# A change to a kernel

A Trainium2 kernel in Tile. Each change is traced through the code before it is run; then its result is given, and at the end why.

## The inputs

From the reference program:

~~~python
D_MODEL = 1024
BATCH = 1
SEQ = 1024
DEPTH = 2
N_MIXERS = 4
ROPE_THETA = 500000.0
Q_BLOCK = 128
LN_EPS = 1e-5
RMS_EPS = 1e-6
MAX_POS_OFFSET = 4096
DIFF_HEADS = 8
DIFF_HEAD_DIM = 64
FOX_HEADS = 16
FOX_HEAD_DIM = 64
MLA_HEADS = 16
MLA_NOPE = 64
MLA_ROPE = 32
MLA_V = 64
MLA_Q_RANK = 384
MLA_KV_RANK = 256
MOBA_HEADS = 16
MOBA_HEAD_DIM = 64
MOBA_BLOCK = 256
MOBA_TOPK = 3
MOBA_Q_CHUNK = 32
PARTIAL_ROT = 64 // 4
D_FF = 2816
CONV_WIDTH = 3
DEEPNORM_ALPHA = (2 * DEPTH) ** 0.25
DEEPNORM_BETA = (8 * DEPTH) ** -0.25
kernel_name = 'hybrid_interleaved_diff_fox_mla_moba_convffn'
~~~

The reference program's inputs, by name, type and shape:

~~~text
x: float32 [1, 1024, 1024]
positions: int32 [1, 1024]
diff_w_qkv: float32 [1, 1024, 3072]
diff_lambda_q1: float32 [1, 64]
diff_lambda_k1: float32 [1, 64]
diff_lambda_q2: float32 [1, 64]
diff_lambda_k2: float32 [1, 64]
diff_subln_g: float32 [1, 128]
diff_w_o: float32 [1, 1024, 1024]
fox_w_in: float32 [1, 1024, 3088]
fox_b_f: float32 [1, 16]
fox_w_o: float32 [1, 1024, 1024]
mla_w_down: float32 [0, 1024, 672]
mla_q_norm_g: float32 [0, 384]
mla_kv_norm_g: float32 [0, 256]
mla_w_uq: float32 [0, 384, 1536]
mla_w_ukv: float32 [0, 256, 2048]
mla_w_o: float32 [0, 1024, 1024]
moba_w_qkv: float32 [0, 1024, 3072]
moba_w_o: float32 [0, 1024, 1024]
ffn_w_in: float32 [2, 1024, 5632]
ffn_conv_w: float32 [2, 3, 2816]
ffn_conv_b: float32 [2, 2816]
ffn_w_out: float32 [2, 2816, 1024]
ln1_g: float32 [2, 1024]
ln1_b: float32 [2, 1024]
ln2_g: float32 [2, 1024]
ln2_b: float32 [2, 1024]
~~~

## The kernel

This version passes the check below. Parts that the changes do not touch are left out, as marked.

~~~python
import math
from contextlib import ExitStack
from functools import partial
import numpy as np
import concourse.bass as bass
from concourse import mybir
F32 = mybir.dt.float32
F32R = mybir.dt.float32r
BF16 = mybir.dt.bfloat16
I32 = mybir.dt.int32
AF = mybir.ActivationFunctionType
ALU = mybir.AluOpType
AX = mybir.AxisListType
PSUM = bass.MemoryType.PSUM
DRAM = bass.MemoryType.DRAM
P = 128
S = 1024
D = 1024
KT = D // P
NP = 8
FF = 2816
NF = FF // P
DH = 64
ALPHA = math.sqrt(2.0)
LN_EPS = 1e-5
RMS_EPS = 1e-6
LAM_INIT = 0.2
BIG = 3.0e38
ROPE_THETA = 500000.0
AHEAD = 6
EARLY = 8
D_EV, D_ROT, D_CUT, D_TV = 1, (9, 10), ((14, 14), (18, 20)), 1
D_V = 5, 9
LAG, VLAG, W_C = 1, 0, 2
FL = 1
TR = ((0, 1), (2, 3, 4), (5, 6, 7), ())
PIN = 1
PSF, PSN, PN17 = (0,), 3, 0
PN1, PN2, PN3 = 256, 0, 256
PF = (0, 0, 0, 0)
S2, S3 = 1, 1
M7, G4 = 15, 5
T_ST, N_R, N_A = 2, 4, 6
X0_A, X0_B, X1 = 1, 2.5, 14
W_V, FRAC = 1, 0
POOL_SUMS = (1, 2, 5, 6, 7)
class Trunk:
    def __init__(self, ctx, tc, ins, out):
        self.tc, self.nc = tc, tc.nc
        self.i, self.out = ins, out
        pool = lambda **k: ctx.enter_context(tc.tile_pool(**k))
        self.cp = pool(name="const", bufs=1)
        self.xp = pool(name="act", bufs=16)
        self.wp = pool(name="wgt", bufs=3)
        self.qp = pool(name="qkv", bufs=7)
        self.tp = pool(name="tmp", bufs=4)
        self.pp = pool(name="prob", bufs=5)
        self.tt = pool(name="probT", bufs=3)
        self.lp = pool(name="bcast", bufs=2)
        self.sp = pool(name="small", bufs=8)
        self.ps = pool(name="psS", bufs=2, space=PSUM)
        self.pm = pool(name="psM", bufs=4, space=PSUM)
        self.dr = pool(name="scr", bufs=1, space=DRAM)
        self.nid = 0
    def nm(self, s):
        self.nid += 1
        return f"{s}_{self.nid}"
    def small(self, w=1, tag="sm", bufs=8):
        return self.sp.tile([P, w], F32, tag=f"{tag}{w}", name=self.nm(tag), bufs=bufs)
    def tmp(self, dt=F32, pool=None, tag="t", **k):
        return (pool or self.tp).tile([P, 1024], dt, tag=tag, name=self.nm(tag), **k)
    def split(self, hi, lo, src, scale=None):
        nc = self.nc
        nc.scalar.activation(hi, src, AF.Copy, scale=1.0 if scale is None else scale)
        if scale is None:
            nc.vector.tensor_tensor(lo, src, hi.bitcast(F32), op=ALU.subtract)
        else:
            nc.vector.scalar_tensor_tensor(
                lo, src, scale, hi.bitcast(F32), op0=ALU.mult, op1=ALU.subtract)
    def mm3(self, out, wh, wl, xh, xl, start, stop, onto=False):
        mm = partial(self.nc.tensor.matmul, skip_group_check=onto)
        mm(out, wh, xh, start=start, stop=False)
        mm(out, wh, xl, start=False, stop=False)
        mm(out, wl, xh, start=False, stop=stop)
    def weight(self, src):
        return self.cut(self.fetch(src))
    def fetch(self, src):
        st = self.wp.tile([P, 1024], F32, tag="wst", name=self.nm("wst"), bufs=2)
        self.nc.sync.dma_start(st, src)
        return st
    def cut(self, st, alt=None):
        if alt:
            wh, wl = alt
        else:
            wh = self.wp.tile([P, 1024], F32R, tag="wh", name=self.nm("wh"))
            wl = self.wp.tile([P, 1024], F32R, tag="wl", name=self.nm("wl"))
        self.split(wh, wl, st)
        return wh, wl
    def consts(self):
        nc, cp, i = self.nc, self.cp, self.i
        self.ident = cp.tile([P, P], F32, name="ident")
        nc.sync.dma_start(self.ident, i["ident"])
        mask = self.spare()[:, :P]
        nc.sync.dma_start(mask, i["mask"])
        self.mask = cp.tile([P, S], BF16, name="mask")
        nc.gpsimd.memset(self.mask[:, :S - P], 0.0)
        nc.vector.tensor_scalar(self.mask[:, S - P:], mask, -1.0, None, op0=ALU.mult)
        self.qz = [[cp.tile([P, P], F32R, name=f"qz{h}{b}") for b in range(2)] for h in range(2)]
        for h in range(2):
            for t in self.qz[h]:
                nc.gpsimd.memset(t[64 - 64 * h:128 - 64 * h, :].bitcast(F32), 0.0)
        self.nz = [0, 0]
        self.ones = cp.tile([P, P], F32, name="ones")
        nc.vector.memset(self.ones, 1.0)
        self.cw, self.cb = [], []
        for l in range(2):
            cw = cp.tile([P, NF, 3], F32, name=f"cw{l}")
            cb = cp.tile([P, NF], F32, name=f"cb{l}")
            nc.sync.dma_start(cw, i["cw"][l])
            nc.sync.dma_start(cb, i["cb"][l])
            self.cw.append(cw)
            self.cb.append(cb)
        self.eps_rms = cp.tile([P, 1], F32, name="eps_rms")
        nc.vector.memset(self.eps_rms, RMS_EPS)
        self.eps_ln = cp.tile([P, 1], F32, name="eps_ln")
        nc.vector.memset(self.eps_ln, LN_EPS)
        self.gsub = cp.tile([P, 1], F32, name="gsub")
        nc.sync.dma_start(self.gsub, i["subln"])
        nc.vector.tensor_scalar(self.gsub, self.gsub, (1.0 - LAM_INIT) * -0.5 / P, None, op0=ALU.mult)
    def lam(self):
        nc = self.nc
        lv = self.spare()[:, :4 * DH].rearrange("p (a d) -> p a d", a=4)
        nc.sync.dma_start(lv, self.i["lam"].broadcast_to([P, 4, DH]))
        d = self.cp.tile([P, 2], F32, name="lamd")
        for j in range(2):
            nc.vector.tensor_tensor(lv[:, 2 * j], lv[:, 2 * j], lv[:, 2 * j + 1], op=ALU.mult)
            nc.vector.tensor_reduce(d[:, j:j + 1], lv[:, 2 * j], axis=AX.X, op=ALU.add)
        nc.scalar.activation(d, d, AF.Exp)
        self.nlam = self.cp.tile([P, 1], F32, name="nlam")
        nc.vector.tensor_tensor(self.nlam, d[:, 1:2], d[:, 0:1], op=ALU.subtract)
        nc.vector.tensor_scalar(self.nlam, self.nlam, -LAM_INIT, None, op0=ALU.add)
    def spare(self, dt=F32):
        return self.qp.tile([P, 1024], dt, tag="q1", name=self.nm("sp"))
    def rope_angles(self):
        nc, q = self.nc, self.nc.gpsimd
        rot = self.rot = self.cp.tile([P, 2], F32, name="rot")
        q.dma_start(rot, self.i["rot"])
        pos = self.spare(I32)[:, :P]
        q.dma_start(pos, self.i["pos"])
        a = self.spare()
        ang, n, cos, sin = self.angles = [a[:, j * P:j * P + P] for j in range(4)]
        nc.vector.tensor_copy(ang, pos)
        nc.vector.tensor_scalar(ang, ang, rot[:, 0:1], None, op0=ALU.mult)
        magic = 1.5 * 2.0 ** 23
        nc.vector.tensor_scalar(n, ang, 1.0 / (2 * math.pi), magic, op0=ALU.mult, op1=ALU.add)
        nc.vector.tensor_scalar(n, n, -magic, None, op0=ALU.add)
        rest = 2 * math.pi
        for bits in (8, 19, 30, 60):
            part = math.floor(rest * 2.0 ** bits) / 2.0 ** bits if bits < 60 else rest
            rest -= part
            nc.vector.scalar_tensor_tensor(ang, n, -part, ang, op0=ALU.mult, op1=ALU.add)
        pi_f = float(np.nextafter(np.float32(math.pi), np.float32(0)))
        nc.vector.tensor_scalar(n, ang, math.pi / 2, None, op0=ALU.is_gt)
        nc.vector.tensor_scalar(cos, ang, math.pi / 2, None, op0=ALU.add)
        nc.vector.scalar_tensor_tensor(n, n, -2 * math.pi, cos, op0=ALU.mult, op1=ALU.add)
        nc.vector.tensor_scalar(n, n, pi_f, -pi_f, op0=ALU.min, op1=ALU.max)
        nc.vector.tensor_scalar(ang, ang, pi_f, -pi_f, op0=ALU.min, op1=ALU.max)
    def rope_tables(self):
        nc, q = self.nc, self.nc.gpsimd
        ang, n, cos, sin = self.angles
        nc.scalar.activation(cos, n, AF.Sin)
        nc.scalar.activation(sin, ang, AF.Sin)
        nc.vector.tensor_scalar(sin, sin, self.rot[:, 1:2], None, op0=ALU.mult)
        tab = self.lp.tile([P, 1024], F32, tag="lg", name="rope")
        self.cos, self.sin = tab[:, 0:512], tab[:, 512:1024]
        for t, dst, name in ((cos, self.cos, "rc"), (sin, self.sin, "rs")):
            dr = self.dr.tile([64, 512], F32, name=name)
# ... lines 178 to 184 left out
    def exp_table(self):
        nc = self.nc
        with self.tc.tile_critical(no_gpsimd_drain=True):
            nc.scalar.preload_act_table_set("natural_log_exp_and_others")
            for t in self.angles[2:]:
                nc.scalar.copy(t[:, :1], t[:, :1])
    def xtile(self, which):
        return self.xp.tile([P, 512], F32R, tag=which, name=self.nm(which))
    def load_x(self, c, kts=range(0, KT, 2)):
        for kt in kts:
            st = self.tmp(pool=self.pp, tag="p")
            self.nc.sync.dma_start(
                st.rearrange("p (k n) -> p k n", k=2),
                self.i["xT"][:, kt:kt + 2, c * 512:c * 512 + 512])
            for j in range(2):
                h, l = self.xtile("xh"), self.xtile("xl")
                self.split(h, l, st[:, j * 512:j * 512 + 512])
                self.xh[kt + j, c], self.xl[kt + j, c] = h, l
    def dense_steps(self, ps, wh, wl, c, m=P):
        for kt in range(KT):
            self.mm3(ps, wh[:, kt * m:kt * m + m], wl[:, kt * m:kt * m + m],
                     self.xh[kt, c], self.xl[kt, c], kt == 0, kt == KT - 1)
            yield
    def dense(self, *a):
        for _ in self.dense_steps(*a):
            pass
    def mbank(self):
        return self.pm.tile([P, 512], F32, tag="m", name=self.nm("m"))
    def sbank(self):
        return self.ps.tile([P, 1024], F32, tag="s", name=self.nm("s"))
    def qtile(self, par):
        return self.qp.tile([P, 1024], F32R, tag=f"q{par}", name=self.nm("q"))
    def move(self, *pairs):
        for dst, src in pairs:
            self.nc.sync.dma_start(dst.bitcast(F32), src.bitcast(F32))
    def split_q(self, l, par, src, scale, sl, lo):
        a, b = par[0][:, sl], par[1][:, sl]
        self.split(a, lo, src, scale)
        hi = slice(0, 64) if l else slice(64, P)
        lo_ = slice(64, P) if l else slice(0, 64)
        self.move((b[hi], a[64:]), (b[lo_], lo[64:]), (a[64:], lo[:64]))
    def split_k(self, l, p, t, src, sl):
        a, b, lo = t[2][:, sl], t[3][:, sl], t[4][:, sl]
        self.split(a, lo, src)
        self.move((b[64:], a[64:]), (b[:64], a[64:]), (a[64:], a[:64]))
        if l:
            self.move((t[7][:64, sl], lo[64:]))
            if p:
                self.sum_rows(p, t, sl)
    def sum_rows(self, p, t, sl):
        for h in range(2):
            self.nc.sync.dma_start(t[4 + 3 * h][64:66, sl].bitcast(F32), self.cd[:, 2 * p + h, sl])
    def after(self, n, fn, *args):
        self.queue.append([n, partial(fn, *args)])
    def step(self):
        next(self.fill, None)
        self.pulse()
    def pulse(self):
        for e in self.queue:
            e[0] -= 1
        due = [e for e in self.queue if e[0] <= 0]
        self.queue = [e for e in self.queue if e[0] > 0]
        for e in due:
            e[1]()
    def ahead(self, i):
        if i < len(self.slabs):
            self.stage[i] = self.fetch(self.slabs[i])
    def ready(self, i):
        if i < len(self.slabs):
            self.w[i] = self.cut(self.stage.pop(i))
    def first_loads(self):
        nc = self.nc
        st = [self.wp.tile([P, 1024], F32, tag="wst", name=self.nm("wst"), bufs=2) for _ in range(2)]
        for s in range(2):
            self.w[s] = [self.wp.tile([P, 1024], F32R, tag=t, name=self.nm(t)) for t in ("wh", "wl")]
# ... lines 260 to 268 left out
    def first_pair_rotary(self, t):
        dst = [self.tmp() for s in range(3)]
        self.xh, self.xl = {}, {}
        with self.tc.tile_critical(no_gpsimd_drain=True):
            self.nc.scalar.preload_act_table_set("trig_and_small")
        self.rope_angles()
# ... lines 275 to 291 left out
        for c in range(2):
# ... lines 293 to 296 left out
            if c == 0:
                self.turn(dst, r, 1)
                self.halves(dst, t, 1, 0)
                self.halves(dst, t, 1, 1)
            self.after(2 + 2 * c, self.turn_v, 0, c, dst[2], *t[5:7], True)
        self.ahead(4)
    def first_pair(self, l, t):
# ... lines 304 to 306 left out
        for c in range(2):
            if c == 1:
                self.transposes(self.acc, 1, range(2))
                self.turn_v(l, 0, dst, *t[5:7])
                self.transposes(self.acc, 1, range(2, KT), True)
                self.gate_logits(1)
                self.forget_gates()
# ... lines 314 to 319 left out
            if c:
                self.forget_sums(t)
                self.after(3, self.turn_v, l, c, dst, *t[5:7], True)
    def project(self, l, p, t):
        dst, r, i = [None] * 3, {}, 3 * p
        order = ((0, 0), (1, 0), (0, 1), (1, 1), (2, 0), (2, 1)) if l == 0 else \
            [(s, c) for s in range(3) for c in range(2)]
        for n, (s, c) in enumerate(order):
# ... lines 328 to 348 left out
            if s == 2:
                self.after(D_V[c], self.turn_v, l, c, dst[2], *t[5:7], True)
            if c:
                del self.w[i + s]
    def result(self, l, p, s, c, ps, dst, t):
        sl = slice(c * 512, c * 512 + 512)
        if dst is not None:
            self.nc.scalar.activation(dst[:, sl], ps, AF.Copy, scale=-DH ** -0.5 if s == 0 else 1.0)
        elif s == 0:
            if c == 0:
                self.qlo = self.tp.tile([P, 1024], F32R, tag="t", name=self.nm("ql"))
            self.split_q(l, t[:2], ps, -DH ** -0.5, sl, self.qlo[:, sl])
        else:
            self.split_k(l, p, t, ps, sl)
    def halves(self, dst, t, c, j):
        sl = slice(c * 512, c * 512 + 512)
        if j == 0:
            self.split_q(0, t[:2], dst[0][:, sl], None, sl, dst[0][:, sl].bitcast(F32R))
        else:
            self.split_k(0, 0, t, dst[1][:, sl], sl)
    def gather(self, dst, r, c):
        if "t" not in r:
            r["t"] = self.tmp()
        t = r["t"][:, c * 512:c * 512 + 512]
        for j, x in enumerate(dst[:2]):
            for h in range(2):
                rows = 64 * j + 32 * h
                n = slice(c * 512 + h * 256, c * 512 + h * 256 + 256)
                self.nc.sync.dma_start(t[rows:rows + 32, :256], x[48:80, n])
                for y in range(2):
                    self.nc.sync.dma_start(t[rows + y:rows + 32:2, 256:], x[49 - y:80:2, n])
    def turn(self, dst, r, c):
        nc = self.nc
        t = r["t"][:, c * 512:c * 512 + 512]
        r1, r2, cs = t[:, :256], t[:, 256:], slice(c * 256, c * 256 + 256)
        nc.vector.tensor_tensor(r2, r2, self.sin[:, cs], op=ALU.mult)
        nc.vector.tensor_tensor(r1, r1, self.cos[:, cs], op=ALU.mult)
        nc.vector.tensor_tensor(r2, r2, r1, op=ALU.add)
        for j, x in enumerate(dst[:2]):
            for h in range(2):
                rows = 64 * j + 32 * h
                nc.sync.dma_start(x[48:80, c * 512 + h * 256:c * 512 + h * 256 + 256], r2[rows:rows + 32])
    def turn_v(self, l, g, vf, va, vb, wait=False):
        tb = self.mbank()
        for j in range(4):
            self.nc.tensor.transpose(tb[:, j * P:j * P + P],
                                     vf[:, (4 * g + j) * P:(4 * g + j + 1) * P], self.ident)
        if wait:
            self.after(D_TV, self.cut_v, l, g, tb, va, vb)
        else:
            self.cut_v(l, g, tb, va, vb)
    def cut_v(self, l, g, tb, va, vb):
        if l == 0:
            self.split(va[:, g * 512:g * 512 + 512], vb[:, g * 512:g * 512 + 512], tb)
        else:
            t3 = tb.rearrange("p (k d) -> p k d", k=4)
            v3 = [t.rearrange("p (k d) -> p k d", k=8)[:, 4 * g:4 * g + 4] for t in (va, vb)]
            for h in range(2):
                self.split(v3[h][:, :, 64 * h:64 * h + 64],
                           v3[h][:, :, 64 - 64 * h:128 - 64 * h], t3[:, :, 64 * h:64 * h + 64])
    def scores(self, l, q, kd, kl, h, qt):
        nc = self.nc
        r, rows = (0, slice(0, 66)) if l else (64 * h, slice(0, P))
        qz = self.qz[h][self.nz[h] % 2]
        self.nz[h] += 1
        nc.gpsimd.tensor_copy(qz[r:r + 64, :], q[r:r + 64, qt * P:qt * P + P])
        ln = (qt + 1) * P
        sb = self.sbank()
        for c in range((ln + 511) // 512):
            ks = slice(c * 512, min(c * 512 + 512, ln))
            nc.tensor.matmul(sb[:, ks], q[:, qt * P:qt * P + P], kd[:, ks], start=True, stop=False)
            nc.tensor.matmul(sb[:, ks], qz[rows], kl[rows, ks], start=False, stop=True)
        mn = self.small(tag="nm")
        nc.vector.tensor_tensor_reduce(sb[:, :ln], sb[:, :ln], self.mask[:, S - ln:], 1.0, BIG,
                                       ALU.add, ALU.min, mn)
        return sb, ln, mn
    def diff_jobs(self, p, t):
        jobs = []
        for c4 in range(4):
            pts = []
            for qt in (2 * c4, 2 * c4 + 1):
                pr = {}
                jobs += [(qt, partial(self.diff_scores, t, qt, j, pr, pts)) for j in range(2)]
            jobs[-1] += (Values(self, 0, p, c4, pts, t, c4 == 3),)
        return jobs
    def diff_scores(self, t, qt, j, pr, pts):
        nc = self.nc
        sb, ln, mn = self.scores(0, t[j], t[2 + j], t[4], j, qt)
        lsum = self.small(tag="ls")
        yield
        pt = self.tmp(pool=self.wp, tag="wst", bufs=2) if j else self.tmp(pool=self.pp, tag="p")
        nc.scalar.activation(pt[:, :ln], sb[:, :ln], AF.Exp, bias=mn, scale=-1.0, accum_out=lsum)
        yield
        rs = self.small(tag="rs")
        nc.vector.reciprocal(rs, lsum)
        if j == 0:
            nc.vector.tensor_scalar(pt[:, :ln], pt[:, :ln], rs, None, op0=ALU.mult)
            pr["p"] = pt
        else:
            p0 = pr["p"][:, :ln]
            nc.vector.tensor_tensor(rs, rs, self.nlam, op=ALU.mult)
            nc.vector.scalar_tensor_tensor(p0, pt[:, :ln], rs, p0, op0=ALU.mult, op1=ALU.add)
            pts.append(pr["p"])
        yield
    def of_tile(self, p):
        if p not in self.ofs:
            self.ofs[p] = self.otile()
        return self.ofs[p]
    def diff_values(self, of, ob, c4):
        nc = self.nc
        osl = of[:, c4 * 256:c4 * 256 + 256]
        nc.scalar.copy(osl, ob[:, :256])
        sr = self.tp.tile([P, 512], F32, tag="sq", name=self.nm("sq"), bufs=1)
        sq, rd = sr[:, :256], sr[:, 256:]
        nc.scalar.activation(sq, osl, AF.Square)
        for _ in range(FL):
            yield
        ms, done = ob[:, 256:], []
        yield
        self.after(1, lambda: done.append(nc.tensor.matmul(ms, self.ones, sq, start=True, stop=True)))
        yield
        while not done:
            yield
        nc.scalar.activation(rd, ms, AF.Ln, scale=1.0 / P, bias=self.eps_rms)
        nc.scalar.activation(rd, rd, AF.Exp, scale=-0.5)
        nc.scalar.activation(sq, rd, AF.Square)
        yield
        nc.vector.scalar_tensor_tensor(osl, osl, self.gsub, rd, op0=ALU.mult, op1=ALU.mult)
        nc.vector.scalar_tensor_tensor(sq, ms, P * RMS_EPS, sq, op0=ALU.add, op1=ALU.mult)
        nc.vector.scalar_tensor_tensor(osl, sq, -3.0 * P, osl, op0=ALU.add, op1=ALU.mult)
    def otile(self):
        return self.tp.tile([P, 1024], F32, tag="of", name=self.nm("of"), bufs=1)
    def gate_logits(self, c):
        nc = self.nc
        if c == 0:
            st = self.tmp()[:, :P]
            nc.sync.dma_start(st, self.i["wf"])
            w = self.tmp(F32R, pool=self.pp, tag="p")
            self.wf = w[:, :P], w[:, P:2 * P]
            for t in self.qz[0] + self.qz[1]:
                nc.gpsimd.memset(t[64:66, :].bitcast(F32), 1.0)
            self.split(*self.wf, st)
            self.bf = self.cp.tile([16, 1], F32, name="bf")
            nc.sync.dma_start(self.bf, self.i["bf"])
            self.z = self.tmp()
            self.zd = self.dr.tile([16, 1024], F32, name="zd")
            self.tri = self.cp.tile([P, P], F32, name="tri")
            nc.sync.dma_start(self.tri, self.i["tri"])
        ps = self.mbank()
        for kt in range(KT):
            ws = slice(16 * kt, 16 * kt + 16)
            self.mm3(ps[:16], self.wf[0][:, ws], self.wf[1][:, ws], self.xh[kt, c], self.xl[kt, c],
                     kt == 0, kt == KT - 1)
        nc.vector.tensor_scalar(self.z[:16, c * 512:c * 512 + 512], ps[:16], self.bf, None, op0=ALU.add)
    def forget_gates(self):
        nc = self.nc
        nc.sync.dma_start(self.zd, self.z[:16])
        w = self.tmp(pool=self.pp, tag="p")
        z, e, u, l, c = [w[:, j * P:j * P + P] for j in range(5)]
        self.chl = w[:, 5 * P:7 * P].bitcast(F32R)
        nc.sync.dma_start(z, self.zd.rearrange("h (b t) -> (h b) t", t=P))
        nc.vector.scalar_tensor_tensor(u, z, -1.0, z, op0=ALU.mult, op1=ALU.max)
        nc.scalar.activation(e, u, AF.Exp, scale=-1.0)
        nc.vector.tensor_scalar(u, e, 2.0, None, op0=ALU.add)
        nc.vector.reciprocal(u, u)
        nc.vector.tensor_tensor(e, e, u, op=ALU.mult)
        nc.vector.tensor_tensor(u, e, e, op=ALU.mult)
        nc.vector.tensor_scalar(l, u, 1.0 / 17, None, op0=ALU.mult)
        for k in (15, 13, 11, 9, 7, 5, 3, 1):
            nc.vector.scalar_tensor_tensor(l, l, 1.0 / k, u if k > 1 else e, op0=ALU.add, op1=ALU.mult)
        nc.vector.tensor_scalar(z, z, 0.0, None, op0=ALU.min)
        nc.vector.scalar_tensor_tensor(l, l, -2.0, z, op0=ALU.mult, op1=ALU.add)
        nc.vector.tensor_tensor_scan(c, self.ones, l, 0.0, op0=ALU.mult, op1=ALU.add)
        self.c = c
    def forget_sums(self, t):
        nc, c = self.nc, self.c
        tb = self.mbank()
        nc.tensor.matmul(tb[:, 0:1], self.tri, c[:, P - 1:P], start=True, stop=True)
        nc.vector.tensor_scalar(c, c, tb[:, 0:1], None, op0=ALU.add)
        hl = self.chl[:, :P], self.chl[:, P:]
        self.split(*hl, c)
        self.cd = self.dr.tile([2, 16, 1024], F32, name="cd")
        for j in range(2):
            nc.sync.dma_start(self.cd[j].rearrange("h (b t) -> (h b) t", t=P), hl[j].bitcast(F32))
        self.sum_rows(0, t, slice(0, 1024))
        tc = self.mbank()
        nc.tensor.transpose(tc[:, :P], c, self.ident)
        self.cq = self.cp.tile([P, 16, 8], F32, name="cq")
        nc.vector.tensor_copy(self.cq.rearrange("p a b -> p (a b)"), tc[:, :P])
    def fox_jobs(self, p, t):
        jobs = []
        for c4 in range(4):
            for h in range(2):
                pts = []
                jobs += [(qt, partial(self.fox_scores, p, h, t, qt, pts)) for qt in (2 * c4, 2 * c4 + 1)]
                jobs[-1] += (Values(self, 1, p, c4, pts, t, c4 == 3 and h == 1, h),)
        return jobs
    def fox_scores(self, p, h, t, qt, pts):
        nc = self.nc
        cq = self.cq[:, 2 * p + h, qt:qt + 1]
        sb, ln, mn = self.scores(1, t[h], t[2 + h], t[4 + 3 * h], h, qt)
        lsum = self.small(tag="ls")
        nc.vector.scalar_tensor_tensor(mn, mn, cq, cq, op0=ALU.subtract, op1=ALU.add)
        yield
        pt = self.tmp() if qt % 4 == 3 else self.tmp(pool=self.pp, tag="p")
        nc.scalar.activation(pt[:, :ln], sb[:, :ln], AF.Exp, bias=mn, scale=-1.0, accum_out=lsum)
        yield
        rs = self.small(tag="rs")
        nc.vector.reciprocal(rs, lsum)
        nc.vector.tensor_scalar(pt[:, :ln], pt[:, :ln], rs, None, op0=ALU.mult)
        pts.append(pt)
        yield
    def fox_values(self, of, ob, c4, h):
        r = 64 * h
        osl = of[r:r + 64, c4 * 256:c4 * 256 + 256]
        self.nc.scalar.copy(osl, ob[64 - r:128 - r, :256])
        yield
        self.nc.vector.tensor_tensor(osl, ob[r:r + 64, :256], osl, op=ALU.add)
    def attention(self, l):
        nc = self.nc
        self.od = self.dr.tile([NP, P, 1024], F32, name=f"od{l}")
        tiles = lambda p: [self.qtile((p + l) % 2) for _ in range(7)] + \
            ([self.lp.tile([P, 1024], F32R, tag="lg", name=self.nm("kb"))] if l else [])
        self.slabs = [self.i[f"w{l}"][s * NP + p] for p in range(NP) for s in range(3)]
        self.slabs += [self.i[f"wo{l}"][k] for k in range(8)]
        self.w, self.stage, self.queue = {}, {}, []
        self.ofs = {}
        if l == 1:
            self.gate_logits(0)
        cur = tiles(0)
        self.first_pair(l, cur) if l else self.first_pair_rotary(cur)
        live, values = [], []
        for p in range(NP):
# ... lines 582 to 586 left out
            jobs = (self.diff_jobs if l == 0 else self.fox_jobs)(p, cur)
            done = 0
            if l == 1 and p == 0:
                for done in range(1, EARLY + 1):
                    self.step()
            total, acc, base = sum(j[0] + 1 + W_C for j in jobs) - (W_V * 10 if l == 0 else 0), 0, done
            def steps(goal):
                nonlocal done
                while done < min(goal - 0.5, n):
                    self.step()
                    done += 1
            for job in jobs:
                live, values = self.tick(live, values, job)
                w = job[0] + 1 + W_C - (W_V * self.coming(values) if l == 0 else 0)
                acc += w
                goal = base + (n - base) * acc / total
                steps(done + (goal - done) * FRAC)
                values = self.tock(values)
                steps(goal)
            while done < n:
                self.step()
                done += 1
            next(self.fill, None)
            cur = nxt
# ... lines 611 to 624 left out
    def tick(self, live, values, job):
# ... lines 626 to 635 left out
        for e in live:
# ... lines 637 to 641 left out
            if e[1] == 2 + LAG + VLAG:
                if e[2] is not None:
                    ready.append(e[2])
            else:
                keep.append(e)
        return keep, values + ready
    def coming(self, values):
        n = sum(v.c4 + 1 - v.kp // 2 for v in values)
        return min(n, 1 if values and values[0].l == 0 else 2)
    def tock(self, values):
        n = 1 if values and values[0].l == 0 else 2
        for v in values:
            n -= v.turn(n)
        for v in values:
            v.finish()
        return [v for v in values if not v.over]
    def accumulate(self, acc, ps, alpha):
        if alpha is None:
            self.nc.vector.tensor_tensor(acc, ps, acc, op=ALU.add)
        else:
            self.nc.vector.scalar_tensor_tensor(acc, acc, alpha, ps, op0=ALU.mult, op1=ALU.add)
    def fetch_o(self, l, k):
        t = self.lp.tile([P, 1024], F32, tag="lg", name=self.nm("og")) if l == 0 and k < 2 else self.tmp()
        self.nc.sync.dma_start(t, self.od[k])
        self.og[k] = t
    def load_o(self, k, src=None, cs=(0, 1)):
        src = self.og[k] if src is None else src
        for c in cs:
            self.oh[k, c], self.ol[k, c] = self.xtile("xh"), self.xtile("xl")
            self.split(self.oh[k, c], self.ol[k, c], src[:, c * 512:c * 512 + 512])
    def o_lhs(self, k, tt):
        ts = slice(tt % 4 * P, tt % 4 * P + P)
        return self.oh[k, tt // 4][:, ts], self.ol[k, tt // 4][:, ts]
    def load_acc(self, tt):
        a = self.qp.tile([P, 1024], F32, tag=f"q{self.own}", name=self.nm("acc")) if tt < 7 else \
            self.tmp(pool=self.pp, tag="p")
        self.nc.sync.dma_start(a, self.resid[tt])
        self.acc.append(a)
    def accumulate(self, tt, n, ps, alpha, norm=None):
        a = self.acc[tt][:, n * 512:n * 512 + 512]
        self.nc.vector.scalar_tensor_tensor(
            a, a, alpha, ps, op0=ALU.mult, op1=ALU.add,
            **({} if norm is None else {"accum_out": norm.sums[:, tt, n:n + 1]}))
    def out_mm(self, ps, k, tt, n, first, last):
        wh, wl = self.w[24 + k]
        ns = slice(n * 512, n * 512 + 512)
        self.mm3(ps, *self.o_lhs(k, tt), wh[:, ns], wl[:, ns], k == first, k == last)
    def out_ahead(self, l, c):
        if c == 0:
            self.oh, self.ol, self.og = {}, {}, {}
            self.fetch_o(l, 0)
            self.after(8, self.load_o, 0, None, (0,))
        else:
            self.ahead(25)
            self.after(3, self.load_o, 0, None, (1,))
            self.after(4, self.fetch_o, l, 1)
            self.after(6, self.ready, 25)
            self.after(8, self.load_o, 1)
# ... lines 700 to 729 left out
    def out_late(self, l):
# ... lines 731 to 736 left out
        def finished(tt, n, ps):
            self.after(1, self.accumulate, tt, n, ps, 1.0, norm)
            if n:
                st = []
                self.after(2, lambda: st.append(norm.stats(tt)))
                self.after(N_R, lambda: norm.root(st[0]))
                self.after(N_A, lambda: norm.apply(st[0], tt))
        for k in range(4, 7):
            for (tt, n), ps in bank.items():
                self.out_mm(ps, k, tt, n, 4, 7)
                yield
            if k == 4:
                self.w[31] = self.cut(self.stage.pop(31), [
                    self.tt.tile([P, 1024], F32R, tag="pt", name=self.nm("wa")) for _ in range(2)])
# ... lines 751 to 767 left out
        self.w.clear()
    def transposes(self, acc, c, kts=range(KT), pair=False):
        for kt in kts:
            tb = self.sbank()[:, :512] if pair and kt % 2 else self.mbank()
            for j in range(4):
                self.nc.tensor.transpose(tb[:, j * P:j * P + P],
                                         acc[4 * c + j][:, kt * P:kt * P + P], self.ident)
            h, l = self.xtile("xh"), self.xtile("xl")
            self.split(h, l, tb)
            self.xh[kt, c], self.xl[kt, c] = h, l
    def turned(self, kt, c):
        tb = self.mbank()
        for j in range(4):
            self.nc.tensor.transpose(tb[:, j * P:j * P + P],
                                     self.acc[4 * c + j][:, kt * P:kt * P + P], self.ident)
        return tb
    def x_first(self, kt):
        tb = self.turned(kt, 0)
        if kt % 2 == 0:
            self.xf[kt] = self.tmp(pool=self.pp, tag="p")
        self.nc.scalar.copy(self.x_raw(kt), tb)
        self.x_split(1 + kt // 4, kt % 4, tb)
    def x_raw(self, kt):
        return self.xf[kt - kt % 2][:, kt % 2 * 512:kt % 2 * 512 + 512]
    def x_second(self):
        sub = partial(self.nc.vector.tensor_tensor, op=ALU.subtract)
        sums = []
        s1 = lambda i: sums[i // 2][:, i % 2 * 512:i % 2 * 512 + 512]
        def t1(i):
            if i % 2 == 0:
                sums.append(self.tmp())
            sub(s1(i), self.turned(i, 1), self.x_raw(i))
            self.x_split(5, i, s1(i))
        def t2(i):
            tb = self.turned(i + 4, 1)
            sub(s1(i), tb, s1(i))
            self.x_split(3, i, tb)
        def t3(i):
            sub(self.x_raw(i), s1(i), self.x_raw(i))
            self.x_split(7, i, self.x_raw(i))
        def t4(i):
            sub(self.x_raw(i + 4), self.x_raw(i + 4), s1(i))
            self.x_split(4, i, self.x_raw(i + 4))
        for i in range(4):
            self.after(X1 + i, t1, i)
            self.after(X1 + 4 + 2 * i, t2, i)
            self.after(X1 + 5 + 2 * i, lambda i=i: self.x_split(6, i, s1(i)))
            self.after(X1 + 14 + 2 * i, t3, i)
            self.after(X1 + 22 + 2 * i, t4, i)
    def x_split(self, m, i, src):
        if m in (1, 3, 5, 7):
            h, l = self.xtile("xh"), self.xtile("xl")
        else:
            par = self.own if m == 6 or (m == 4 and i < 3) else 1 - self.own
            hl = self.qtile(par)
            h, l = hl[:, :512], hl[:, 512:]
        self.split(h, l, src)
        self.x[m, i] = h, l
    def up_operand(self, g, u, m):
        lo, hi = slice(0, 512), slice(512, 1024)
        tt = self.nc.vector.tensor_tensor
        if m == 5:
            tt(u[:, lo], u[:, lo], u[:, hi], op=ALU.add)
        elif m == 6:
            tt(g[:, lo], u[:, lo], g[:, lo], op=ALU.subtract)
        elif m == 3:
            tt(u[:, lo], g[:, hi], g[:, lo], op=ALU.subtract)
        elif m == 7:
            tt(g[:, lo], u[:, hi], g[:, lo], op=ALU.subtract)
        src = {1: g, 2: g, 3: u, 4: u, 5: u, 6: g, 7: g}[m][:, hi if m in (2, 4) else lo]
        self.flip = not self.flip
        hl = self.wp.tile([P, 1024], F32R, tag="wh" if self.flip else "wl", name=self.nm("wo"))
        self.split(hl[:, :512], hl[:, 512:], src)
        return hl
    def up_steps(self, l, acc):
        nc = self.nc
        self.flip = False
        st, early = {}, []
        seq = [(0, 1), (1, 1), (0, 2), (1, 2), (2, 1), (2, 2)]
# ... lines 847 to 850 left out
        def make(f, m):
            d = st.setdefault(f, {})
            if m == 1:
                d["wg"] = self.tmp(pool=self.tt, tag="pt") if f == 2 else \
                    self.wp.tile([P, 1024], F32, tag="wst", name=self.nm("wg"), bufs=2)
                nc.sync.dma_start(d["wg"], self.i["wi"][l, f])
            elif m == 5:
                d["wu"] = self.tmp()
                nc.sync.dma_start(d["wu"], self.i["wi"][l, NF + f])
            d[m, "w"] = self.up_operand(d["wg"], d.get("wu"), m)
        def product(f, m):
# ... lines 862 to 866 left out
            elif f < 3 and (m == 1 or (f, m) == (2, 2)):
                if f != 1 and m == 1:
                    early.append(self.sbank())
                n = f == 1 or m == 2
                d[m] = early[-1][:, n * 512:n * 512 + 512]
# ... lines 872 to 878 left out
        def take(f, m):
            d = st[f]
            ps = d[m]
            lo, hi = slice(0, 512), slice(512, 1024)
            if m == 1:
                d["g"] = self.qp.tile([P, 1024], F32, tag=f"q{1 - self.own}", name=self.nm("sg")) \
                    if f < 2 else self.tmp(pool=self.pp, tag="p")
            elif m == 5:
                d["b"] = self.tmp(pool=self.tt, tag="pt")
            dst = d["b" if m in (5, 7, 4) else "g"][:, lo if m in (1, 2, 5, 7) else hi]
            if m in (1, 5, 6, 4):
                nc.scalar.copy(dst, ps)
            else:
                nc.vector.tensor_tensor(dst, ps, dst, op=ALU.add)
        def takes(f, m):
            if f == 2 and m in (1, 2):
                return
            take(f, m)
            if (f, m) == (1, 4):
                take(2, 1)
            elif (f, m) == (2, 5):
                take(2, 2)
            if m == 4 and f > 1:
                self.gated(l, f, st.pop(f))
            elif f == 2 and m in (6, 3):
                self.gated(l, m == 3, st.pop(m == 3))
        return [([partial(make, *x)], partial(product, *x), partial(takes, *x)) for x in seq]
    def ffn(self, l):
        return Ffn(self, self.up_steps(l, self.acc), *self.down_steps(l))
    def gated(self, l, f, d):
# ... lines 909 to 918 left out
        if f == NF - 1:
            with self.tc.tile_critical(no_gpsimd_drain=True):
                nc.scalar.preload_act_table_set("natural_log_exp_and_others")
                nc.scalar.copy(t[:, :1], t[:, :1])
        nc.vector.tensor_tensor(t[:, :512], t[:, :512], d["b"][:, 512:], op=ALU.mult)
        nc.vector.tensor_tensor(t[:, 512:], t[:, 512:], d["b"][:, :512], op=ALU.mult)
        (nc.gpsimd if f == NF - 1 else nc.sync).dma_start(self.ad[f], t)
    def down_steps(self, l):
        nc = self.nc
        H = NF // 2
# ... lines 929 to 932 left out
        passes = ((1, 5), (6, 3), (7, 2), (4,))
        seq = [m for ms in passes for m in ms]
        first = {outs[m]: m for m in reversed(seq)}
        last = {outs[m]: m for m in seq}
        at = {}
        def when(i, fn, *args):
            at.setdefault(i, []).append(partial(fn, *args))
        n_h = 0
        def load_a(k, *blocks):
            nonlocal n_h
            for r in blocks:
                if r == 12 or (r, k) == (22, H - 1):
                    if n_h % 2 == 0:
                        self.half = self.qp.tile([P, 1024], F32, tag=f"q{1 - self.own}", name=self.nm("ha"))
                    a[r, k] = self.half[:, n_h % 2 * 512:n_h % 2 * 512 + 512]
                    n_h += 1
                else:
                    tag = "xh" if (3 * k + (11, 21, 22).index(r)) % 2 == 0 else "xl"
                    a[r, k] = self.xp.tile([P, 512], F32, tag=tag, name=self.nm("ha"))
                c = r // 10 - 1
                nc.sync.dma_start(a[r, k], self.ad[(r % 10 - 1) * H + k][:, c * 512:c * 512 + 512])
        lo, hi = slice(0, 512), slice(512, 1024)
        def load_b(n, k):
            def tile(narrow):
                return self.wp.tile([P, 1024], F32, tag="wst", name=self.nm("wb"), bufs=2) if narrow else \
                    self.tmp(pool=self.tt, tag="pt")
            def half(tag):
                return self.xp.tile([P, 512], F32, tag=tag, name=self.nm("hb"))
            w = self.i["wd"][l]
            if n == 3:
                b["t", k], b[21, k] = half("xh"), half("xl")
                nc.sync.dma_start(b["t", k], self.t2[k])
                nc.sync.dma_start(b[21, k], w[H + k][:, lo])
                return
            t = tile(k % 2)
            if n == 0:
                nc.sync.dma_start(t, w[k])
                b[11, k], b[12, k] = t[:, lo], t[:, hi]
            elif n == 1:
                nc.sync.dma_start(t[:, lo], self.t1[k])
                nc.sync.dma_start(t[:, hi], w[H + k][:, hi])
                b["t", k], b[22, k] = t[:, lo], t[:, hi]
            else:
                nc.sync.dma_start(t, w[H + k])
                b[21, k], b[22, k] = t[:, lo], t[:, hi]
                b[12, k] = half("xl" if k % 2 else "xh")
                nc.sync.dma_start(b[12, k], w[k][:, hi])
        def sides(m, k):
            def sub(dst, x, y, op=ALU.subtract):
                nc.vector.tensor_tensor(dst, x, y, op=op)
                return dst
# ... lines 984 to 993 left out
            if m == 3:
                x = self.tp.tile([P, 512], F32, tag="t", name=self.nm("ds"))
# ... lines 996 to 1003 left out
        def make(m, k):
            nonlocal n_a
            self.flip = not self.flip
            bt = self.wp.tile([P, 1024], F32R, tag="wh" if self.flip else "wl", name=self.nm("wo"))
            j = n_a % 6
            n_a += 1
            at = self.qtile(1 - self.own) if j == 0 else \
                self.tp.tile([P, 1024], F32R, tag="of", name=self.nm("oa"), bufs=1) if j == 1 else \
                self.pp.tile([P, 1024], F32R, tag="p", name=self.nm("oa"))
            ops[m, k] = at, bt
            for t, src in zip((at, bt), sides(m, k)):
                self.split(t[:, lo], t[:, hi], src)
        banks = {}
        def product(m, ks):
# ... lines 1018 to 1026 left out
            for j in range(4):
                js = slice(j * P, j * P + P)
                jl = slice(512 + j * P, 512 + j * P + P)
                for k in ks:
                    x, w = ops[m, k]
                    self.mm3(banks[m][j], x[:, js], x[:, jl], w[:, lo], w[:, hi],
                             k == 0 and not more, k == H - 1, more)
                if ks[-1] == H - 1 and (j or m == 4):
# ... lines 1035 to 1039 left out
        def drain(m, j):
            r, c = outs[m]
            t = acc[4 * r + j][:, c * 512:c * 512 + 512]
            nc.vector.scalar_tensor_tensor(
                t, t, ALPHA if first[r, c] == m else 1.0, banks[m][j], op0=ALU.mult, op1=ALU.add,
                **({"accum_out": self.norm2.sums[:, 4 * r + j, c:c + 1]} if last[r, c] == m else {}))
            if m == 4:
                st.append(self.norm2.stats(4 + j))
                self.norm2.root(st[-1])
                if j:
# ... lines 1050 to 1052 left out
            elif m == 2:
                if j == 0:
                    st.append(self.norm2.tiles(0, 4))
                self.norm2.stats(j, st[0])
        st = []
        LEAD, G = 10, 2
        steps, start = [], 0
        for n, ms in enumerate(passes):
            g = G4 if n == 3 else G
            groups = [(k,) for k in range(H - g)] + [tuple(range(H - g, H))]
            for ks in groups:
                for m in ms:
                    steps.append(([partial(make, m, k) for k in ks], partial(product, m, ks),
                                  partial(drain, m, 3) if ks[-1] == H - 1 and m != 4 else None))
            for k in range(H):
                i = start + min(len(ms) * k, len(ms) * len(groups) - 1) - (LEAD if n < 3 else 8)
                when(i, load_b, n, k)
                if n < 2:
                    when(i, load_a, k, *((11, 21, 22), (12,))[n])
            start = len(steps)
        def load_acc(tt):
            t = self.qp.tile([P, 1024], F32, tag=f"q{self.own}", name=self.nm("acc")) if tt < 7 else \
                self.tmp(pool=self.pp, tag="p")
            nc.sync.dma_start(t, self.hs[tt])
            acc.append(t)
            self.acc = acc
        for tt in range(8):
            when(-4 if tt < 4 else 1 + tt, load_acc, tt)
        def norm():
            self.norm2 = Norm(self, acc, "ln2", l)
        when(6, norm)
        m6 = len(steps) - (H + 1 - G4)
        when(m6 + S2, lambda: self.norm2.root(st[0]))
        for tt in range(4):
            when(m6 + S2 + S3 + tt // 2, lambda tt=tt: self.norm2.apply(st[0], tt))
        if l == 0:
            self.xh, self.xl = {}, {}
        return steps, at
    def run(self):
        dram = lambda n, k: self.dr.tile([k, P, 1024], F32, name=n)
        self.hd, self.hs = dram("hd", 8), dram("hs", 8)
        self.ad = [self.dr.tile([P, 1024], F32, name=f"ad{f}") for f in range(NF)]
        self.t1, self.t2 = [[self.dr.tile([P, 512], F32, name=f"{n}_{k}") for k in range(NF // 2)]
                            for n in ("ta", "tb")]
        self.resid = self.i["x"].rearrange("(t p) d -> t p d", p=P)
        for l in range(2):
            self.own = (NP + l) % 2
            self.attention(l)
            self.ff.run()
            self.resid = self.hd
class Values:
    def __init__(self, k, l, p, c4, pts, t, last, h=0):
        self.k, self.l, self.p, self.c4, self.pts, self.last, self.h = k, l, p, c4, pts, last, h
        self.v = t[5 + h:6 + h] if l else t[5:7]
        self.kp, self.tb, self.hl, self.ob, self.end, self.over = 0, [], [], None, None, False
    def turn(self, n):
        m = 0
        while m < n and self.kp < 2 * self.c4 + 2:
            self.turn_one()
            m += 1
        return m
    def turn_one(self):
        k, nc, kp = self.k, self.k.nc, self.kp
        tb = k.mbank()
        diag = kp == 2 * self.c4
        parts = [(kp, 0, 0, 256), (kp + 1, 256, 1 if diag else 0, 128 if diag else 256)]
        w = 0
        for kt, col, q0, n in parts:
            for q in range(q0, 2):
                nc.tensor.transpose(tb[:, w:w + P], self.pts[q][:, kt * P:kt * P + P], k.ident)
                w += P
        self.tb.append((tb, w, parts))
        self.kp += 2
    def evacuate(self):
        k = self.k
        for tb, w, parts in self.tb:
            hl = k.tt.tile([P, 1024], F32R, tag="pt", name=k.nm("pt"))
            k.split(hl[:, :w], hl[:, 512:512 + w], tb[:, :w])
            self.hl.append((hl, parts))
        self.tb = []
    def products(self):
        k, mm = self.k, self.k.nc.tensor.matmul
        if self.hl and self.ob is None:
            self.ob = k.mbank()
        for hl, parts in self.hl:
            for kt, col, q0, n in parts:
                o, vs = self.ob[:, q0 * P:256], slice(kt * P, kt * P + P)
                h, l = hl[:, col:col + n], hl[:, 512 + col:512 + col + n]
                first, last = kt == 0, kt == 2 * self.c4 + 1
                if self.l == 0:
                    k.mm3(o, self.v[0][:, vs], self.v[1][:, vs], h, l, first, last)
                else:
                    mm(o, self.v[0][:, vs], h, start=first, stop=False)
                    mm(o, self.v[0][:, vs], l, start=False, stop=last)
                if last:
                    of = k.of_tile(self.p)
                    self.end = k.diff_values(of, self.ob, self.c4) if self.l == 0 else \
                        k.fox_values(of, self.ob, self.c4, self.h)
        self.hl = []
    def finish(self):
        if self.end is not None and next(self.end, True):
            self.over = True
            if self.last and self.p < NP - 1:
                self.k.nc.sync.dma_start(self.k.od[self.p], self.k.ofs.pop(self.p))
class Ffn:
    def __init__(self, k, up, down, at):
        self.k, self.steps, self.at, self.up = k, up + down, at, len(up)
        self.makes, self.first, self.made = [], [], 0
        for mk, _, _ in self.steps:
            self.first.append(len(self.makes))
            self.makes += mk
    def make(self, n):
        while self.made < min(len(self.makes), n):
            self.made += 1
            self.makes[self.made - 1]()
# ... lines 1168 to 1170 left out
        for i, (_, run, after) in enumerate(self.steps):
# ... lines 1172 to 1180 left out
class Norm:
    def __init__(self, k, acc, which, l):
        self.k, self.acc, self.which, self.l = k, acc, which, l
        nc = k.nc
        self.sums = k.sp.tile([P, 8, 2], F32, tag="sums", name=k.nm("sums"), bufs=2)
        self.g, self.b = [k.lp.tile([P, 1024], F32, tag="lg", name=k.nm("lg")) for _ in range(2)]
        nc.sync.dma_start(self.g, k.i[f"{which}_g"][l:l + 1].broadcast_to([P, 1024]))
        nc.sync.dma_start(self.b, k.i[f"{which}_b"][l:l + 1].broadcast_to([P, 1024]))
        nc.scalar.activation(self.g, self.g, AF.Copy, scale=-0.5)
        self.final = which == "ln2" and l == 1
    def norm(self, tt):
        st = self.stats(tt)
        self.root(st)
        self.apply(st, tt)
    def tiles(self, t0, n=1):
        k = self.k
        return (t0, [k.small(tag="nm") for _ in range(n)],
                *[k.small(n, f"n{j}", 4 if n == 1 else 1) for j in range(3)])
    def stats(self, tt, st=None):
        k, nc = self.k, self.k.nc
        st = self.tiles(tt) if st is None else st
        j = tt - st[0]
        nm, v = st[1][j], st[2][:, j:j + 1]
        nc.vector.tensor_scalar(nm, self.sums[:, tt, 0:1], self.sums[:, tt, 1:2], -1.0 / D,
                                op0=ALU.add, op1=ALU.mult)
        junk = k.tp.tile([P, 1024], BF16, tag="sq", name=k.nm("junk"), bufs=1)
        nc.scalar.activation(junk, self.acc[tt], AF.Square, bias=nm, accum_out=v)
        return st
    def root(self, st):
        nc, (_, _, v, y, t) = self.k.nc, st
        nc.scalar.activation(y, v, AF.Ln, scale=1.0 / D, bias=self.k.eps_ln)
        nc.scalar.activation(y, y, AF.Exp, scale=-0.5)
        nc.vector.tensor_scalar(v, v, 1.0 / D, LN_EPS, op0=ALU.mult, op1=ALU.add)
        if v.shape[1] == 1:
            nc.vector.scalar_tensor_tensor(t, y, v, y, op0=ALU.mult, op1=ALU.mult)
        else:
            nc.vector.tensor_tensor(t, y, y, op=ALU.mult)
            nc.vector.tensor_tensor(t, t, v, op=ALU.mult)
        nc.vector.scalar_tensor_tensor(y, t, -3.0, y, op0=ALU.add, op1=ALU.mult)
    def apply(self, st, tt):
# ... lines 1221 to 1224 left out
        nm, y, t = st[1][tt - st[0]], st[3][:, j], st[4][:, j]
        n = (PN1 if tt < 7 else PN17) if self.which == "ln1" else PN2 if tt < 4 else PF[tt - 4] if self.final else PN3
        h0, h1 = slice(1024 - n, 1024), slice(0, 1024 - n)
        if n:
            nc.vector.tensor_tensor(t, nm, y, op=ALU.mult)
            nc.scalar.activation(a[:, h0], a[:, h0], AF.Identity, scale=y, bias=t)
            nc.gpsimd.tensor_tensor(a[:, h0], a[:, h0], self.g[:, h0], op=ALU.mult)
        u = k.tmp(pool=k.tt, tag="pt") if self.final and tt > 3 else a
        nc.vector.scalar_tensor_tensor(u[:, h1], a[:, h1], nm, self.g[:, h1], op0=ALU.add, op1=ALU.mult)
        if n:
            nc.gpsimd.tensor_tensor(a[:, h0], a[:, h0], self.b[:, h0], op=ALU.add)
        parts = (slice(0, 512), slice(512, 1024)) if tt == 7 and not n else (h1,)
        for ns in parts:
# ... lines 1238 to 1243 left out
def _layout(inputs):
# ... lines 1245 to 1249 left out
    def slabs(w):
        k, n = w.shape
        return np.ascontiguousarray(
            w.reshape(KT, P, n // P, P).transpose(2, 1, 0, 3).reshape(n // P, P, KT * P))
# ... lines 1254 to 1261 left out
    d = {
        "ident": np.eye(P),
        "rot": rot,
        "mask": np.where(row[None, :] > row[:, None], np.float32(-BIG), np.float32(0)),
        "tri": (row[:, None] // 8 == row[None, :] // 8) & (row[:, None] < row[None, :]),
        "x": x,
        "xT": x.T.reshape(KT, P, S).transpose(1, 0, 2),
# ... lines 1269 to 1288 left out
def kernel(**inputs):
# ... lines 1290 to 1292 left out
    arrays = _layout(inputs)
    nc = bacc.Bacc("TRN2", target_bir_lowering=False, num_devices=1, dynamic_dma_scratch_size=1024)
    aps = {k: nc.dram_tensor(f"in_{k}", v.shape, mybir.dt.from_np(v.dtype), kind="ExternalInput").ap()
           for k, v in arrays.items()}
    out = nc.dram_tensor("out", (S, D), F32, kind="ExternalOutput").ap()
# ... lines 1298 to 1303 left out
~~~

## The check

Each version is built for the chip and then run in the instruction-level simulator with its race detector on. The run must end, and the outputs must be finite and agree with the reference within bounds. A version can fail by a data race, a semaphore race, a deadlock, NaN or inf, wrong values, a read of memory that it has not written, or a refusal by the build. The simulator fills memory that was never written with NaN and refuses most reads of bytes that still belong to an earlier tile. Tile gives a tile its slot at its first write; tiles of one tag take their slots in the order in which the code first writes them, while other ready work may be reordered; a deadlock over slots is found when the kernel is built. The race detector takes semaphore waits and drains, with what follows from them, as order. Queue order serves between TensorE's matmuls and transposes, except in the row-tile case below; on another engine it does not order a compute instruction's write after an earlier compute instruction's read, whatever the distance. It also counts as data races, when nothing orders them, two engines on one PSUM bank and 32-partition quadrant, reads included; two matmuls from different row tiles of one tiling mode into one bank and quadrant; and two Pool instructions in which different Q7 cores both read or both write the same 16 partitions, the cores being counted from each operand's start partition. A wait on an engine's compute instruction covers its earlier compute instructions. Most reads of SBUF or PSUM bytes last written under another tensor's name are refused, padding included.

## Change 1, to the kernel above

~~~diff
--- before.py
+++ after.py
@@ -110,8 +110,8 @@
             for t in self.qz[h]:
                 nc.gpsimd.memset(t[64 - 64 * h:128 - 64 * h, :].bitcast(F32), 0.0)
         self.nz = [0, 0]
-        self.ones = cp.tile([P, P], F32, name="ones")
-        nc.vector.memset(self.ones, 1.0)
+        self.ones = cp.tile([P, P], F32R, name="ones")
+        nc.vector.memset(self.ones.bitcast(F32), 1.0)
         self.cw, self.cb = [], []
         for l in range(2):
             cw = cp.tile([P, NF, 3], F32, name=f"cw{l}")
@@ -458,17 +458,24 @@
         nc = self.nc
         osl = of[:, c4 * 256:c4 * 256 + 256]
         nc.scalar.copy(osl, ob[:, :256])
-        sr = self.tp.tile([P, 512], F32, tag="sq", name=self.nm("sq"), bufs=1)
-        sq, rd = sr[:, :256], sr[:, 256:]
-        nc.scalar.activation(sq, osl, AF.Square)
+        sr = self.tp.tile([P, 512], F32R, tag="sq", name=self.nm("sq"), bufs=1)
+        hi, lo = sr[:, :256], sr[:, 256:]
+        ms, done = ob[:, 256:], []
+        nc.scalar.activation(ms, osl, AF.Square)
+        nc.scalar.copy(hi, ms)
+        nc.vector.tensor_tensor(lo, ms, hi.bitcast(F32), op=ALU.subtract)
         for _ in range(FL):
             yield
-        ms, done = ob[:, 256:], []
         yield
-        self.after(1, lambda: done.append(nc.tensor.matmul(ms, self.ones, sq, start=True, stop=True)))
+        def sums():
+            nc.tensor.matmul(ms, self.ones, hi, start=True, stop=False)
+            nc.tensor.matmul(ms, self.ones, lo, start=False, stop=True)
+            done.append(True)
+        self.after(1, sums)
         yield
         while not done:
             yield
+        sq, rd = self.tp.tile([P, 256], F32, tag="sr", name=self.nm("sr"), bufs=1), ob[:, :256]
         nc.scalar.activation(rd, ms, AF.Ln, scale=1.0 / P, bias=self.eps_rms)
         nc.scalar.activation(rd, rd, AF.Exp, scale=-0.5)
         nc.scalar.activation(sq, rd, AF.Square)
@@ -492,8 +499,6 @@
             nc.sync.dma_start(self.bf, self.i["bf"])
             self.z = self.tmp()
             self.zd = self.dr.tile([16, 1024], F32, name="zd")
-            self.tri = self.cp.tile([P, P], F32, name="tri")
-            nc.sync.dma_start(self.tri, self.i["tri"])
         ps = self.mbank()
         for kt in range(KT):
             ws = slice(16 * kt, 16 * kt + 16)
@@ -506,6 +511,8 @@
         w = self.tmp(pool=self.pp, tag="p")
         z, e, u, l, c = [w[:, j * P:j * P + P] for j in range(5)]
         self.chl = w[:, 5 * P:7 * P].bitcast(F32R)
+        self.tri = w[:, 7 * P:]
+        nc.sync.dma_start(self.tri, self.i["tri"])
         nc.sync.dma_start(z, self.zd.rearrange("h (b t) -> (h b) t", t=P))
         nc.vector.scalar_tensor_tensor(u, z, -1.0, z, op0=ALU.mult, op1=ALU.max)
         nc.scalar.activation(e, u, AF.Exp, scale=-1.0)
@@ -518,7 +525,7 @@
             nc.vector.scalar_tensor_tensor(l, l, 1.0 / k, u if k > 1 else e, op0=ALU.add, op1=ALU.mult)
         nc.vector.tensor_scalar(z, z, 0.0, None, op0=ALU.min)
         nc.vector.scalar_tensor_tensor(l, l, -2.0, z, op0=ALU.mult, op1=ALU.add)
-        nc.vector.tensor_tensor_scan(c, self.ones, l, 0.0, op0=ALU.mult, op1=ALU.add)
+        nc.vector.tensor_tensor_scan(c, self.ones.bitcast(F32), l, 0.0, op0=ALU.mult, op1=ALU.add)
         self.c = c
     def forget_sums(self, t):
         nc, c = self.nc, self.c
~~~

### Trace

1. The hunks in order.
- `consts`: `self.ones` becomes an F32R tile [128,128], filled through `bitcast(F32)`.
- `diff_values`, head: `sr` (tag "sq", bufs=1) becomes F32R with halves `hi`, `lo`. The square goes to PSUM `ms = ob[:, 256:]`. ScalarE copies it to `hi`, VectorE forms `lo`. One matmul becomes two, inside `sums`.
- `diff_values`, tail: `sq` is a new tile [128,256] F32, tag "sr", bufs=1, in pool `tp`. `rd` moves to PSUM `ob[:, :256]`.
- `gate_logits`: the constant tile `tri` and its DMA are removed.
- `forget_gates`: `self.tri` becomes `w[:, 7*P:]` of the "p" tile and is loaded there.
- The scan reads `self.ones.bitcast(F32)`.

2. `self.ones`. The memset writes 1.0 through an F32 view, the same form as the `qz` memsets. It covers all 128×128 elements under the name "ones" in `consts`, before any read. 1.0 is exact in any rounding. The scan reads the F32 view, so it sees the same bits as before. In the new matmuls both operands are F32R (`self.ones` with `hi` or `lo`), as in `mm3`. The Trainium skill does not say whether a float32r operand must come from a rounding write. The `scores` matmul reads `qz` rows that were written by a memset through such a view, which shows the builder accepts that producer.

3. Head of `diff_values`, bank `ob` (tag "m", one 2 KiB bank, 512 fp32).
- `products` writes columns 0:256. For c4=0, kt=0 covers 0:256 with start and kt=1 covers 128:256 with stop.
- `nc.scalar.copy(osl, ob[:, :256])` evacuates that result.
- `activation(ms, osl, AF.Square)` writes columns 256:512 in fp32, a legal 4-byte ScalarE write to PSUM. It is the first write of those columns in this tile, and it precedes both reads.
- `nc.scalar.copy(hi, ms)` writes F32R to SBUF, as `split` does with scale 1.
- `tensor_tensor(lo, ms, hi.bitcast(F32))` has one PSUM input and one SBUF input, which matches `split(h, l, tb)`.

Can ScalarE and VectorE meet on the bank? The VectorE subtraction reads `hi`, so it waits on the ScalarE copy, and that wait covers the earlier ScalarE accesses to `ob`.

4. `sums`. The first matmul has `start=True` on `ms`. The Trainium skill, "PSUM — Partial Sum Buffer", states that such a matmul clears the written-bits of the whole bank but not the data, and overwrites its own output. So the squares that ScalarE left in 256:512 are overwritten, not added to. The second matmul finds the bits set and accumulates. The result is ones·hi + ones·lo, the sum of squares over 128 partitions, as before.

Write after read: matmul one overwrites `ms`, which VectorE read. It takes `hi`, not `lo`, so the order rests on Tile's write-after-read tracking of the tile `ob`, which orders engines by bank within one tile. The value group in 0:256 was stopped and copied out before, so the cleared bits harm nothing. N=256 fits the bank.

5. Tail, operand by operand.
- `activation(rd, ms, Ln)`: PSUM 256:512 to PSUM 0:256, on ScalarE alone. It overwrites bytes that the first ScalarE copy read; Tile tracks that on the same tile.
- `activation(rd, rd, Exp)` works in place in PSUM, with fp32 writes.
- `activation(sq, rd, Square)` is the first write of the "sr" tile, covering all 256 columns.
- `scalar_tensor_tensor(osl, osl, self.gsub, rd)`: one PSUM tensor input (`rd`), with `osl` and the pointer scalar in SBUF, both starting at partition 0.
- `scalar_tensor_tensor(sq, ms, P*RMS_EPS, sq)`: one PSUM input (`ms`).
- The third reads only SBUF.

The same PSUM page warns that a VectorE instruction with two PSUM tensor inputs reads the second as zeros. No instruction here has two. The VectorE read of `rd` depends only on the Exp by data, so it could overlap the ScalarE Square, which also reads `rd`. Both lie in one PSUM tile, where Tile serializes accesses of two engines to one bank, reads included. The arithmetic is unchanged: (v·rd²·128 − 3·128) times osl·gsub·rd, with gsub carrying −0.5/128.

6. Slots. Can the single "sq" or "sr" slot deadlock between consecutive `Values`?
- The old `sr` was held until the last VectorE instruction of the tail. The new one is released after the second matmul in `sums`, which is earlier in the code.
- Tag "sr" is first written at the Square and last read by the final VectorE line, one yield later.
- `tock` calls `finish` on each live value once per job, oldest first. If values n and n+1 run one step apart, value n issues its three VectorE lines before value n+1 writes "sr" in the same call.
- Two values in the very same step would already collide on the old "sq" slot, which was held across the whole generator. The new holds are sub-intervals of that hold.
- `ob` was last read by the VectorE line on `ms` and still is, so the four "m" banks see the same lifetime.

The junk tile of `Norm.stats` under "sq" is 2048 bytes, equal to 512×4.

7. Moved `tri`. `w` has 1024 columns: z, e, u, l, c take 0:640, `chl` takes 640:896, and `tri` takes 896:1024, which is 128 columns and matches the [128,128] source. The ranges do not overlap. The DMA is F32 to F32 on the sync queue, with no cast. The only printed reader is `matmul(tb[:, 0:1], self.tri, c[:, P-1:P])` in `forget_sums`, called after `forget_gates` in `first_pair` for c=1. It reads `c` from the same tile, so the lifetime of `w` does not grow.

The first write of `w` is now this DMA, at the same point in code order among "p" tiles as the `z` DMA. It may have to wait for a slot on the sync queue, as the `z` DMA did. The removed DMA carried no wait that another access used. Lines 314 to 319 are left out.

8. Space. Tag "sr" adds 256×4 = 1024 bytes per partition. Removing `tri` frees 512 bytes, so the net growth is 512. The printed tags in KiB are: act 2×16×2 = 64; wgt 8+12+12 = 32; qkv 2×7×4 = 56; tmp 16+2+4 = 22; prob 20; probT 12; bcast 8. These total 214 KiB = 219136 bytes.

The constants before the change are ident 512, mask 2048, qz 2048, ones 512, cw about 576, cb about 192, cq 512, tri 512, and about eight small tiles of 32 bytes, near 7170 in all. The small pool comes to roughly 1400 bytes. The old total is near 227700 and the new one near 228200. The limit is at most 224 KiB = 229376 less the 1024-byte scratch named in `kernel`, which gives 228352. The margin is at most about 150 bytes, within the error of padding and of tiles in omitted lines. With `tri` kept the sum would exceed the limit, so the fit depends on that move.

9. Weighing. No step shows a fault that is certain. The possible ones, in the order they would be met, are a build refusal for SBUF space (step 8, thin margin that cannot be formed exactly), then a bank conflict on `ob`. The riskiest new access is the pair of ScalarE and VectorE reads of `rd` in PSUM, closed by `rd` and `ms` being slices of the one tile `ob`. The stale squares in `ms` are closed by `start=True`. The forecast is a pass.

Verdict before the run: it passes the check (chance of passing: 72 in 100).

### Result

The version passed the check. It also gave the right result on a Trainium2 chip.

## Why change 1 passed

A near version was refused by the build:

~~~text
ValueError: I-747 (InstTensorTensor): ins[0], tensor 'm_127_729', is in PSUM, which the Pool engine (nc.gpsimd) cannot read or write, and the compiler refuses it. Issue this instruction on nc.vector or nc.scalar, or give it a tensor in SBUF
  line 611, in attention: values = self.tock(values)
  line 663, in tock: v.finish()
  line 1160, in finish: if self.end is not None and next(self.end, True):
  line 467, in diff_values: nc.gpsimd.tensor_tensor(lo, ms, rd, op=ALU.subtract)
~~~

From that version to this one:

~~~diff
--- before.py
+++ after.py
@@ -461,9 +461,8 @@
         sr = self.tp.tile([P, 512], F32R, tag="sq", name=self.nm("sq"), bufs=1)
         hi, lo = sr[:, :256], sr[:, 256:]
-        rd, sq = hi.bitcast(F32), lo.bitcast(F32)
         ms, done = ob[:, 256:], []
         nc.scalar.activation(ms, osl, AF.Square)
         nc.scalar.copy(hi, ms)
-        nc.gpsimd.tensor_tensor(lo, ms, rd, op=ALU.subtract)
+        nc.vector.tensor_tensor(lo, ms, hi.bitcast(F32), op=ALU.subtract)
         for _ in range(FL):
             yield
@@ -477,4 +476,5 @@
         while not done:
             yield
+        sq, rd = self.tp.tile([P, 256], F32, tag="sr", name=self.nm("sr"), bufs=1), ob[:, :256]
         nc.scalar.activation(rd, ms, AF.Ln, scale=1.0 / P, bias=self.eps_rms)
         nc.scalar.activation(rd, rd, AF.Exp, scale=-0.5)
@@ -500,6 +500,4 @@
             self.z = self.tmp()
             self.zd = self.dr.tile([16, 1024], F32, name="zd")
-            self.tri = self.cp.tile([P, P], F32, name="tri")
-            nc.sync.dma_start(self.tri, self.i["tri"])
         ps = self.mbank()
         for kt in range(KT):
@@ -514,4 +512,6 @@
         z, e, u, l, c = [w[:, j * P:j * P + P] for j in range(5)]
         self.chl = w[:, 5 * P:7 * P].bitcast(F32R)
+        self.tri = w[:, 7 * P:]
+        nc.sync.dma_start(self.tri, self.i["tri"])
         nc.sync.dma_start(z, self.zd.rearrange("h (b t) -> (h b) t", t=P))
         nc.vector.scalar_tensor_tensor(u, z, -1.0, z, op0=ALU.mult, op1=ALU.max)
~~~

The riskiest place is the head of `diff_values`, where the squares now land in PSUM: `ms = ob[:, 256:]` is a slice of a bank of tag "m". Every instruction that reads `ms` must run on an engine with a PSUM port. This version forms the low part with `nc.vector.tensor_tensor(lo, ms, hi.bitcast(F32), op=ALU.subtract)`: one PSUM input and one SBUF input, on VectorE.

The near version issued that subtraction as `nc.gpsimd.tensor_tensor(lo, ms, rd, op=ALU.subtract)`. The build refused I-747 because ins[0], tensor 'm_127_729', is in PSUM; ins[0] is `ms`. The deciding rule comes from the message, and the Trainium skill, "PSUM — Partial Sum Buffer", agrees: GpSimd can neither read nor write PSUM. A refused build gives no program, so that version never reached a chip.

The same page closes the other risk. The matmul with `start=True` in `sums` clears the written-bits of the bank and overwrites its output, so the squares left in `ms` are not added in; the second matmul then accumulates the `lo` part. The run on the Trainium2 chip gave the right result. The near version with only the engine changed was not run.

The trace in hindsight. The forecast was right. Step 3 decided it, finding the subtraction on VectorE with one PSUM input; step 4 closed the stale squares with `start=True`.

Step 8 is unsupported in "With `tri` kept the sum would exceed the limit, so the fit depends on that move". It is a guess: 227700 + 1024 = 228724 against at most 228352, from estimated constants and small pool, with a scratch subtraction taken from the partly left-out `kernel`; not run. Step 6 argued from `tock`, which is printed whole, but how far apart two values run depends on `tick`; step 7 rested on `first_pair`. Both `tick` and `first_pair` are partly left out.

The result settles the space doubt, since the build accepted the kernel, and the bank conflict on `ob`, since the race detector reported none.

To carry over. When a change moves an intermediate from SBUF into a PSUM bank, list every instruction that reads or writes it and check its engine: GpSimd has no PSUM access, and a VectorE instruction takes at most one PSUM tensor input. Check too that the first matmul onto engine-written PSUM carries `start=True` where the written-bits may be set and the old data must not be added.
